# A change to a kernel

A Trainium2 kernel in raw Bass. Each change is traced through the code before it is run; then its result is given, and at the end why.

## The inputs

From the reference program:

~~~python
D_MODEL = 1024
BATCH = 1
SEQ = 256
DEPTH = 2
CHUNK = 64
LOOKBACK_CHUNKS = 8
BAND = (LOOKBACK_CHUNKS + 1) * CHUNK
N_MIXERS = 2
N_HEADS = 16
HEAD_DIM = D_MODEL // N_HEADS
MAX_REL = 128
N_REL = 2 * MAX_REL + 1
SSM_GROUP = 16
SSM_GROUPS = D_MODEL // SSM_GROUP
SSM_STATE = 64
DT_MIN = 1e-3
DT_MAX = 1e-1
N_EXPERT_GROUPS = 4
EXPERTS_PER_GROUP = 8
N_EXPERTS = N_EXPERT_GROUPS * EXPERTS_PER_GROUP
TOP_K = 2
D_EXPERT = D_MODEL // 4
RMS_EPS = 1e-6
NEG_BIG = -1e30
kernel_name = "interleaved_chunkattn_s5_hiermoe"
_drawn_inputs = setup_inputs
def setup_inputs(seed: int = 0) -> dict:
    key = jax.random.key(seed)
    ks = jax.random.split(key, 24)
    n_attn = (DEPTH + 1) // 2
    n_ssm = DEPTH // 2
    D, F = D_MODEL, D_EXPERT
    nrm = jax.random.normal
    f32 = jnp.float32
    log_step = jax.random.uniform(ks[5], (n_ssm, SSM_GROUPS), f32,
                                  float(np.log(DT_MIN)), float(np.log(DT_MAX)))
    lam_im_base = jnp.pi * jnp.arange(SSM_STATE, dtype=f32)
    return {
        "x": nrm(ks[0], (BATCH, SEQ, D), f32),
        "norm_mix": 1.0 + 0.02 * nrm(ks[1], (DEPTH, D), f32),
        "norm_ffn": 1.0 + 0.02 * nrm(ks[2], (DEPTH, D), f32),
        "norm_final": 1.0 + 0.02 * nrm(ks[3], (D,), f32),
        "attn_w_qkv": nrm(ks[4], (n_attn, D, 3 * D), f32) * D ** -0.5,
        "attn_w_o": nrm(ks[6], (n_attn, D, D), f32) * D ** -0.5,
        "attn_rel_bias": 0.1 * nrm(ks[7], (n_attn, N_HEADS, N_REL), f32),
        "ssm_lambda_re": -0.5 + 0.01 * nrm(ks[8], (n_ssm, SSM_GROUPS, SSM_STATE), f32),
        "ssm_lambda_im": lam_im_base + 0.01 * nrm(ks[9], (n_ssm, SSM_GROUPS, SSM_STATE), f32),
        "ssm_log_step": log_step,
        "ssm_b_re": nrm(ks[10], (n_ssm, SSM_GROUPS, SSM_STATE, SSM_GROUP), f32) * (2 * SSM_GROUP) ** -0.5,
        "ssm_b_im": nrm(ks[11], (n_ssm, SSM_GROUPS, SSM_STATE, SSM_GROUP), f32) * (2 * SSM_GROUP) ** -0.5,
        "ssm_c_re": nrm(ks[12], (n_ssm, SSM_GROUPS, SSM_GROUP, SSM_STATE), f32) * SSM_STATE ** -0.5,
        "ssm_c_im": nrm(ks[13], (n_ssm, SSM_GROUPS, SSM_GROUP, SSM_STATE), f32) * SSM_STATE ** -0.5,
        "ssm_d": nrm(ks[14], (n_ssm, D), f32),
        "ssm_w_out": nrm(ks[15], (n_ssm, D, 2 * D), f32) * D ** -0.5,
        "moe_w_group_router": nrm(ks[16], (DEPTH, D, N_EXPERT_GROUPS), f32) * D ** -0.5,
        "moe_b_group_router": 0.01 * nrm(ks[17], (DEPTH, N_EXPERT_GROUPS), f32),
        "moe_w_expert_router": nrm(ks[18], (DEPTH, N_EXPERT_GROUPS, D, EXPERTS_PER_GROUP), f32) * D ** -0.5,
        "moe_b_expert_router": 0.01 * nrm(ks[19], (DEPTH, N_EXPERT_GROUPS, EXPERTS_PER_GROUP), f32),
        "moe_w_gate": nrm(ks[20], (DEPTH, N_EXPERTS, D, F), f32) * D ** -0.5,
        "moe_w_up": nrm(ks[21], (DEPTH, N_EXPERTS, D, F), f32) * D ** -0.5,
        "moe_w_down": nrm(ks[22], (DEPTH, N_EXPERTS, F, D), f32) * F ** -0.5,
    }
def setup_inputs(seed=0):
    import zlib
    import numpy as np
    out = dict(_drawn_inputs(seed))
    spreads = {}
    factors = {}
    for name, (base, spread) in spreads.items():
        noise = np.random.default_rng([zlib.crc32(name.encode()), seed]).standard_normal(out[name].shape)
        drawn = base * np.exp(spread * noise) if base else spread * noise
        out[name] = __import__('jax').numpy.asarray(drawn.astype(out[name].dtype))
    for name, factor in factors.items():
        out[name] = (out[name] * factor).astype(out[name].dtype)
    return out
~~~

## The kernel

This version passes the check below. Parts that the changes do not touch are left out, as marked.

~~~python
from contextlib import ExitStack
import numpy as np
import concourse.bass as bass
from concourse import mybir
F32 = mybir.dt.float32
I32 = mybir.dt.int32
ALU = mybir.AluOpType
ACT = mybir.ActivationFunctionType
AX = mybir.AxisListType
P = 128
D = 1024
T = 256
TT = T // P
KT = D // P
H, HD = 16, 64
# ... lines 16 to 19 left out
G, GC, NS = 64, 16, 64
ST = G * NS // P
Q = 8
NK = T // Q
BLK = 4
GJ = G // BLK
JP = GJ // 2
LAGS = Q + 1
EG, EPG = 4, 8
E = EG * EPG
# ... lines 30 to 34 left out
OCT = 2 * ROUND
QS = OCT * CAP
NO = E // OCT
# ... lines 38 to 43 left out
RING = 4
# ... lines 45 to 49 left out
MAT = D * F // P
GU = 2 * MAT
GUB, HTB, DNB = 4, 7, 5
LEAD = (Q - 1) * GC
NT = Q
SPREAD = (6, 4, 2, 0)
TOE_COPIES = 6
REGROUP = (4, 5, 7, 0)
# ... lines 58 to 64 stand in the diff
        base = (nc.sbuf_base + 63) // 64 * 64
        where = [base]
# ... lines 67 to 71 left out
        def sem(name):
            return ctx.enter_context(nc.semaphore(name))
# ... lines 74 to 89 left out
        before = fixed("before", [P, P])
# ... lines 91 to 149 left out
        bbar = at("bbar", [P, 2, ST, GC], 17952)
# ... lines 151 to 153 left out
        lags = bbar[:].rearrange("p a s c -> p (a s c)")
        wbt = over("wbt", [P, 8, 2, Q, GC], xnT_at)
        stage = over("stage", [P, 4, 512], xnT_at)
        tmp = over("tmp", [P, 1024], normw_at)
        dsk = over("dsk", [P, JP, 2, GC], lam_at)
        turned = at("turned", [P, 4, 512], 15904)
# ... lines 160 to 180 left out
        ps = ctx.enter_context(nc.psum_tensor("ps", [P, 8, 512], F32))
# ... lines 182 to 197 left out
        const_turned, const_evac = sem("const_turned"), sem("const_evac")
        wb_stored, wb_loaded = sem("wb_stored"), sem("wb_loaded")
# ... lines 200 to 205 stand in the diff
            sem(n) for n in ("z_used", "xk_ready", "y_done", "gelu_done", "yT_turned", "yT_evac"))
        s_done, nmax_ready, exp_done, p_ready, pt_done, pt_evac_a = (
# ... lines 208 to 216 left out
        class MoeSems:
            def __init__(self, tag):
# ... lines 219 to 223 left out
                self.gslot_ready = sem(f"gslot_ready_{tag}")
                self.first_done = unwatched if tag.startswith("more") else sem(f"first_done_{tag}")
                self.gu_done = sem(f"gu_done_{tag}")
                self.silu_done = sem(f"silu_done_{tag}")
                self.hid_ready = sem(f"hid_ready_{tag}")
                self.hT_done = sem(f"hT_done_{tag}")
                self.hT_evac = sem(f"hT_evac_{tag}")
# ... lines 231 to 234 left out
                self.x_added = sem(f"x_added_{tag}")
# ... lines 236 to 238 left out
        spill = MoeSems("spill")
# ... lines 240 to 245 left out
        class Pass:
            def __init__(self, S, n, rounds=2, tiles=ROUND, layer=None, octet=None, buf=0):
                self.S, self.n, self.rounds, self.tiles, self.layer = S, n, rounds, tiles, layer
                self.octet, self.spill = octet, tiles == 1
                self.k = rounds * n
                self.units = 1 if self.spill else 4
                self.rows = P
                self.xg = xg_o if self.spill else xg
                self.pick = pick_o if self.spill else pick
# ... lines 255 to 263 stand in the diff
            octs = [Pass(main, NO * layer + j, layer=layer, octet=j, buf=j % 2) for j in range(NO)]
            return octs[:2] + [Pass(spill, layer, rounds=1, tiles=1, layer=layer)] + octs[2:]
        def gate_early(p):
            return p.layer == 1 and p.octet == 0
        def group_of(octet):
            return (octet + 1) % NO
        def ahead_slots(full, layer, turn):
            return 1 + layer + 2 * (full is slot_full) if turn == 1 else 0
        def landed(full, layer, s, turn):
            loads = sum(2 * NO - (s < ahead_slots(full, i, 1)) for i in range(layer))
            loads += turn + 1 - (turn >= 1 and s < ahead_slots(full, layer, 1))
# ... lines 275 to 280 stand in the diff
        class Chain:
            def __init__(self, eng, s, start=0):
# ... lines 283 to 288 left out
        def _(sp):
# ... lines 290 to 342 left out
            def gate_up(layer, e, s, half, full, rows=slice(0, MAT)):
                src = (wg, wu)[half][:, bass.ds(E * layer + e, 1), rows].rearrange("p o n -> p (o n)")
                sp.dma_start(ring[:, s, half * MAT + rows.start:half * MAT + rows.stop], src).then_inc(full, 16)
# ... lines 346 to 348 left out
            def experts(layer):
# ... lines 350 to 371 left out
                def load_behind(turn):
# ... lines 373 to 378 left out
                    sp.wait_ge(S.gu_done, k0 + turn + 1)
                    for at in ups[held:]:
                        rows = slice(MAT // 2, MAT) if at == (1, 1 + layer) else slice(0, MAT)
                        gate_up(layer, expert[at], at[1], 1, second_full[at[1]], rows)
                    if held:
                        sp.wait_ge(spill.gu_done, layer + 1)
# ... lines 385 to 387 left out
                    if turn == 2 * NO - 2 and layer == 0:
                        sp.wait_ge(main.gath_done, 4 * NO)
# ... lines 390 to 417 left out
            def load_ahead(layer):
                e = E * layer + OCT * group_of(0) + ROUND
                for half, w in enumerate((wg, wu)):
                    sp.dma_start(ahead_gu[layer][:, half * MAT:(half + 1) * MAT], w[:, e, :]).then_inc(ahead_full, 16)
                sp.dma_start(ahead_d[layer][:], wd[:, e, :]).then_inc(ahead_full, 16)
                if layer:
                    for half, w in enumerate((wg, wu)):
                        sp.dma_start(ahead_gu_next[:, half * MAT:(half + 1) * MAT], w[:, e + 1, :]).then_inc(ahead_full, 16)
            def other_windows(layer):
                most = sp.value_load(count_i[0:1, layer:layer + 1], min_val=0, max_val=T)
                R = more[layer]
                with sp.If(most > CAP):
                    sp.wait_ge(main.down_done, (2 * NO + 1) * (layer + 1))
                    with sp.Fori(0, WINDOWS - 1) as w:
                        with sp.Fori(0, NO) as it:
                            for r in range(2):
                                sp.wait_ge(R.ring_passed, 2 * NO * w + 2 * it + r + 1)
# ... lines 435 to 438 left out
                    sp.wait_ge(R.down_done, 2 * NO * (WINDOWS - 1))
# ... lines 440 to 452 left out
            def load_regrouped():
                sp.wait_ge(ms_ready, 1)
                sp.wait_ge(tr_done, 4)
                rows = a["x"][0].rearrange("(k r u) d -> r k u d", r=BLK, u=TT)
                for r in range(BLK):
                    sp.dma_start(x[NK * r:NK * (r + 1)], rows[r]).then_inc(x_loaded, 16)
# ... lines 459 to 473 left out
            sp.wait_ge(main.gu_done, 2 * NO)
            sp.wait_ge(wb_stored, 48)
# ... lines 476 to 501 left out
        def _(pool):
# ... lines 503 to 508 left out
            def weigh_rows(layer):
                dst, last = (xn, xw)[layer], 2 * RING * (layer + 1)
# ... lines 511 to 516 left out
                pool.wait_ge(mix_added, last - 2)
                weighed(1, slice(0, late))
                pool.wait_ge(mix_added, last - 1)
                weighed(0, slice(0, P)).then_inc(rows_ready, 1)
                pool.wait_ge(mix_added, last)
# ... lines 522 to 601 left out
            def chunk_outputs(pairs):
                pool.wait_ge(const_evac, 2)
                for i in pairs:
                    if i == 1:
                        pool.wait_ge(main.down_done, 2)
                    if i == 2:
                        pool.wait_ge(main.gu_done, 2)
                    lags = slice(2 * i + 1, 2 * i + 3)
                    t = tmp[:].rearrange("p (l s c) -> p l s c", l=2, c=GC)
                    cr, ci = (wC[:, 0, r].unsqueeze(1).to_broadcast([P, 2, ST, GC]) for r in range(2))
                    ar, ai = (apw[:, r, lags].unsqueeze(3).to_broadcast([P, 2, ST, GC]) for r in range(2))
                    pc(G_.tensor_tensor(wC[:, lags, 0], cr, ar, ALU.mult))
                    pc(G_.tensor_tensor(t, ci, ai, ALU.mult))
                    pc(G_.tensor_tensor(wC[:, lags, 0], wC[:, lags, 0], t, ALU.add))
                    pc(G_.tensor_tensor(wC[:, lags, 1], ci, ar, ALU.mult))
                    pc(G_.tensor_tensor(t, cr, ai, ALU.mult))
                    ins = G_.tensor_tensor(wC[:, lags, 1], wC[:, lags, 1], t, ALU.subtract)
                    pc(ins)
# ... lines 620 to 623 left out
            def chunk_inputs(i):
                mine = slice(8 * i, 8 * (i + 1))
                t = tmp[:].rearrange("p (s m c) -> p s m c", s=8, c=GC)
                br, bi = (bbar[:, r, mine].unsqueeze(2).to_broadcast([P, 8, Q, GC]) for r in range(2))
                ar, ai = (apw[:, r, 0:Q, mine].rearrange("p l s -> p s l").unsqueeze(3).to_broadcast([P, 8, Q, GC])
                          for r in range(2))
                pc(G_.tensor_tensor(wbt[:, :, 0], br, ar, ALU.mult))
                pc(G_.tensor_tensor(t, bi, ai, ALU.mult))
                pc(G_.tensor_tensor(wbt[:, :, 0], wbt[:, :, 0], t, ALU.subtract))
                pc(G_.tensor_tensor(wbt[:, :, 1], br, ai, ALU.mult))
                pc(G_.tensor_tensor(t, bi, ar, ALU.mult))
                pool.wait_ge(raw_loaded, 16 * (1 + i))
                pc(G_.tensor_tensor(dsk[:].rearrange("p j a c -> p (j a) c"), dsk[:].rearrange("p j a c -> p (j a) c"),
                                    ident[:, 0:GC].unsqueeze(1).to_broadcast([P, GJ, GC]), ALU.mult))
# ... lines 638 to 643 stand in the diff
            wc, ws, u1, u2, u3, d8 = (sc[:, j, :] for j in range(6))
            def square():
# ... lines 646 to 650 left out
            def steps():
                def turned(ap):
                    return ap.rearrange("p (b j) -> p j b", b=BLK)
                pc(G_.tensor_copy(wc.rearrange("p (j b) -> p j b", b=BLK), turned(par[:, 3, :])))
                pc(G_.tensor_copy(ws.rearrange("p (j b) -> p j b", b=BLK), turned(par[:, 4, :])))
                pc(G_.tensor_copy(d8.rearrange("p (j b) -> p j b", b=BLK), turned(par[:, 2, :])))
                for i in range(3):
                    square()
                    if i < 2:
                        pc(G_.tensor_tensor(d8, d8, d8, ALU.mult))
                G_.tensor_tensor(d8, d8, d8, ALU.mult).then_inc(tables_ready, 1)
            def tables(sizes):
                co, si = (t[:].rearrange("p j b k -> p (j b) k") for t in (cosT, sinT))
                if sizes[0] == 1:
                    pool.wait_ge(main.gu_done, 2)
                    pc(G_.memset(co[:, :, 0:1], 1.0))
                    pc(G_.memset(si[:, :, 0:1], 0.0))
                for m in sizes:
                    t = t_tmp[:, 0:ST * m].rearrange("p (s m) -> p s m", m=m)
                    wcb = wc.unsqueeze(2).to_broadcast([P, ST, m])
                    wsb = ws.unsqueeze(2).to_broadcast([P, ST, m])
                    c0, s0 = co[:, :, 0:m], si[:, :, 0:m]
                    c1, s1 = co[:, :, m:2 * m], si[:, :, m:2 * m]
                    pc(G_.tensor_tensor(c1, c0, wcb, ALU.mult))
                    pc(G_.tensor_tensor(s1, s0, wcb, ALU.mult))
                    pc(G_.tensor_tensor(t, s0, wsb, ALU.mult))
                    pc(G_.tensor_tensor(c1, c1, t, ALU.subtract))
                    pc(G_.tensor_tensor(t, c0, wsb, ALU.mult))
                    pc(G_.tensor_tensor(s1, s1, t, ALU.add))
                    square()
                if 2 * sizes[-1] == NK:
                    G_.tensor_copy(u1, wc).then_inc(tables_ready, 1)
# ... lines 683 to 700 left out
            load_skip(0)
            discrete_inputs()
# ... lines 703 to 719 stand in the diff
            G_.memset(decayT[:, :, :, 0:1], 0.0).then_inc(tables_ready, 1)
            pool.wait_ge(rows_ready, 3)
            for l in (5, 3, 1):
                G_.memset(toe(l, slice(0, GC * (Q - 1 - l))), 0.0)
# ... lines 724 to 730 left out
            pool.wait_ge(main.x_added, 4 * (2 * NO - 1) + 2)
# ... lines 732 to 734 left out
        def _(act):
# ... lines 736 to 739 left out
            def square_rows():
                act.wait_ge(main.x_added, 4 * (2 * NO - 1) + 2)
                for tt in range(TT):
                    nc.scalar.activation(xn[:, tt, 512:D], x[:, tt, 0:512], ACT.Square, accum_out=small[:, 7, tt:tt + 1])
                act.wait_ge(main.x_added, 4 * (2 * NO - 1) + 3)
# ... lines 745 to 783 left out
            def evac_pT(hp):
                act.wait_ge(pt_done, hp + 1)
                nc.scalar.copy(pT[:], ps[:, 5:7, 0:3 * P]).then_inc(pt_evac_a, 1)
            def evac_o(hp):
                act.wait_ge(o_done, hp + 1)
                rows = ps[:, 7, 0:T].rearrange("p (t q) -> p t q", t=TT)[:, :, ::-1].rearrange("p t (k r u) -> p u r t k", r=BLK, u=TT)
# ... lines 790 to 812 left out
            def take_gathered(p, us):
                for u in us:
                    if u < p.units:
# ... lines 816 to 819 left out
                        else:
                            nc.scalar.copy(xg[:, 2 * u:2 * u + 2, :], ps[:, DNB + u % 2, :].rearrange("p (c s) -> p c s", c=2))\
                              .then_inc(p.S.xg_evac, 1)
            def take_first(p):
                for u in range(4):
                    r, half = divmod(u, 2)
                    act.wait_ge(p.S.gath_done, 4 * p.n + u + 1)
                    nc.scalar.copy(xg[:, 4 * half:4 * half + 4, P * r:P * (r + 1)],
                                   ps[:, DNB + u % 2, :].rearrange("p (c s) -> p c s", c=4)).then_inc(p.S.xg_evac, 1)
                act.wait_ge(p.S.turn_done, p.n + 1)
                nc.scalar.copy(p.pickT[:], ps[:, 0, :].rearrange("p (r t) -> p r t", r=p.rounds)).then_inc(p.S.pt_evac, 1)
            def take_turned(p):
# ... lines 832 to 854 stand in the diff
                    early = r == p.rounds - 1 and gate_early(p)
                    if after and r == p.rounds - 1:
                        take_gathered(after, (0, 1))
# ... lines 858 to 863 stand in the diff
                            act.wait_ge(after.S.gu_done, after.k + 1)
                            nc.scalar.activation(sg[:, 0, 0:F // ROUND], ps[:, GUB, 0:F // ROUND], ACT.Silu)\
# ... lines 866 to 875 stand in the diff
                        act.wait_ge(disc_ready, 5)
                    if p.spill:
                        for h in (0, 1):
                            part = slice(CAP * h, CAP * (h + 1))
                            ins = nc.scalar.activation(y_sb[part, r, 256 * h:256 * (h + 1)], ps[part, DNB, 0:256], ACT.Copy,
                                                       scale=gslot_o[part, 0:1])
                        ins.then_inc(S.yh_done, 1)
                    else:
                        nc.scalar.activation(y_sb[:, r, 0:512], ps[:, DNB, :], ACT.Copy,
                                             scale=p.gslot[:, r:r + 1]).then_inc(S.yh_done, 1)
                if after and not early:
# ... lines 887 to 890 left out
            def layer_moe(layer):
                nc.scalar.activation(sg[:, 0, 0:1], ones[:, 0:1], ACT.Sqrt)
                for g in range(4):
                    tt, half = divmod(g, 2)
# ... lines 895 to 912 left out
                with act.If(most > CAP):
# ... lines 914 to 918 left out
                    act.wait_ge(more[layer].x_added, 4 + 4 * NO * (WINDOWS - 1))
# ... lines 920 to 926 left out
            def take_outputs(h):
                dst = yT[:].rearrange("p (b f) (u r k) -> p f r u b k", f=2, u=TT, r=BLK)[:, h]
                for b in range(2):
                    act.wait_ge(yT_turned, 2 * h + b + 1)
                    src = ps[:, BANK[4 + 2 * h + b], :].rearrange("p (r u b k) -> p r u b k", r=2, u=TT, b=BLK)
                    for r in range(2):
                        ins = nc.scalar.copy(dst[:, 2 * b + r], src[:, r])
                    ins.then_inc(yT_evac, 1)
            layer_moe(0)
            def copy_down(l):
                down = GC * (Q - 1 - l)
                step = P if l == 7 else 64 if l == 3 else 32
                for r0 in range(0, P - down, step):
                    nc.scalar.copy(toe(l, slice(r0 + down, r0 + down + step)), lags[r0:r0 + step]).then_inc(u_evac_a, 1)
# ... lines 941 to 947 stand in the diff
            norm_root(2)
            def take_spread(some):
                for i in some:
                    act.wait_ge(toe_done, i + 1)
                    nc.scalar.copy(toe(SPREAD[i // 2])[:, 512 * (i % 2):512 * (i % 2 + 1)], ps[:, BANK[4 + i % 4], :]).then_inc(u_evac_a, 1)
# ... lines 953 to 955 left out
            for h in range(2):
                act.wait_ge(in_done, 2 * h + 1)
                nc.scalar.copy(s_in[:, 4 * h:4 * h + 2].rearrange("p j r a s -> p (j r a s)"), ps[:, BANK[4 + 2 * h], :])\
# ... lines 959 to 975 left out
        def _(dve):
# ... lines 977 to 1213 left out
            def take_gslot(p):
                dve.wait_ge(p.S.turn_done, p.n + 1)
                if p.spill:
                    V.tensor_copy(gslot_o[:], ps[:, HTB, 256:257]).then_inc(p.S.gslot_ready, 1)
                    return
                for h in range(ROUND):
                    part = slice(CAP * h, CAP * (h + 1))
                    V.tensor_copy(gslot[part, :], ps[part, HTB, 256 + h:256 + h + OCT + ROUND + 1:OCT + ROUND]).then_inc(p.S.gslot_ready, 1)
            def add_combined(p, units):
                order = (0, 2, 1, 3) if p.closes(p.rounds - 1) else range(4)
                for u in units:
# ... lines 1225 to 1230 left out
                    V.tensor_tensor(xs, xs, add, ALU.add).then_inc(p.S.x_added, 1)
            def hidden(p, r, wide):
                dve.wait_ge(p.S.silu_done, p.k + r + 1)
                V.tensor_tensor(hid[:, r, 0:wide], sg[:, r, 0:wide], ps[:, GUB, wide:2 * wide], ALU.mult).then_inc(p.S.hid_ready, 1)
            def moe_dve(p, after, next_pick=None):
                S = p.S
# ... lines 1237 to 1254 stand in the diff
                        add_combined(p, (0, 2))
                    dve.wait_ge(S.down_done, p.downs(r) + p.closes(r))
                    if r == 1 and (p.layer, p.octet) == (0, 0):
                        dve.wait_ge(disc_ready, 5)
                    if p.spill:
                        for h in (2, 3):
                            part = slice(CAP * h, CAP * (h + 1))
                            ins = V.tensor_scalar(y_sb[part, r, 256 * h:256 * (h + 1)], ps[part, DNB, 0:256], gslot_o[part, 0:1],
# ... lines 1263 to 1274 left out
                dve.wait_ge(S.x_added, S.x0 + 4 * p.n + 4)
            def place_factors():
                dve.wait_ge(main.gath_done, 4 * NO)
# ... lines 1278 to 1283 left out
            def take_constants():
                dve.wait_ge(const_turned, 2)
                V.tensor_copy(par[:], ps[:, HTB, 0:5 * ST].rearrange("p (j s) -> p j s", j=5)).then_inc(const_evac, 1)
                dve.wait_ge(const_turned, 3)
                for r in range(2):
                    for half in range(2):
                        for g2 in range(2):
                            part = slice(NS * g2, NS * (g2 + 1))
                            src = ps[part, 2 * r + half, :].rearrange("p (s g c) -> p s g c", g=2, c=GC)[:, :, g2, :]
                            rows = slice(16 * half, 16 * (half + 1))
                            if r == 0:
                                ins = V.tensor_copy(wC[part, 0, 0, rows], src)
# ... lines 1296 to 1316 stand in the diff
                passes = layer_passes(layer)
                routing(layer, passes[0], group_of(0))
# ... lines 1319 to 1321 left out
                for p, after in zip(passes, passes[1:] + [None]):
                    later = [q for q in passes if not (p.spill or q.spill) and q.octet == p.octet + 1]
                    moe_dve(p, after, later[0] if later else None)
                with dve.If(most > CAP):
# ... lines 1326 to 1328 left out
                    dve.sem_inc(W.x_added, 4)
# ... lines 1330 to 1435 left out
        def _(pe):
            mm = nc.tensor.matmul
            def turn_first():
                for g in range(4):
                    tt, half = divmod(g, 2)
# ... lines 1441 to 1449 left out
            def turn_rows(layer):
                for g in range(4):
                    tt, half = divmod(g, 2)
# ... lines 1453 to 1456 left out
            def keep_warm(bank, n):
                for _ in range(n):
                    mm(ps[:, bank, :], ones[:], ident.unsqueeze(1).to_broadcast([P, 4, P]), start=True, stop=True)
# ... lines 1460 to 1482 left out
            def scores(hp):
# ... lines 1484 to 1486 left out
                for h in range(2):
                    rows = slice(HD * h, HD * (h + 1))
# ... lines 1489 to 1502 left out
            def mix(hp):
# ... lines 1504 to 1507 left out
                for h in range(2):
                    rows = slice(HD * h, HD * (h + 1))
# ... lines 1510 to 1564 left out
            def router(layer):
                pe.wait_ge(disc_ready, 1)
                for tt in range(TT):
                    pe.wait_ge(tr_evac, 4 * (layer + 1) + 2 * (tt + 1))
                    for kt in range(KT):
                        ins = mm(ps[:, 5, tt * NR:(tt + 1) * NR], xnT[:, kt, tt * P:(tt + 1) * P], router_w[:, layer, kt, :],
                                 start=(kt == 0), stop=(kt == KT - 1))
                ins.then_inc(logit_done, 1)
                keep_warm(6, WARM["choice"][layer])
                pe.wait_ge(sel_ready, layer + 1)
                mm(ps[:, 3, 0:E], before[:], sel[:, 0, :], start=True, stop=True)
                mm(ps[:, 3, E:2 * E], before[:], sel[:, 1, :], start=True, stop=False)
                mm(ps[:, 3, E:2 * E], ones[:], sel[:, 0, :], start=False, stop=True).then_inc(rank_done, 1)
                mm(ps[:, HTB, 0:E], ones[:], sel[:, 0, :], start=True, stop=False)
# ... lines 1579 to 1585 stand in the diff
                    if u >= 2:
                        pe.wait_ge(p.S.xg_evac, 4 * p.n + u - 1)
                    if p.spill:
                        cs, n, cols = range(KT), CAP, pick_o
                    else:
                        cs, n, cols = range(2 * u, 2 * u + 2), QS, pick
# ... lines 1592 to 1597 stand in the diff
                                         pick[:, tt, part].rearrange("p e s -> p (e s)"), start=(tt == 0), stop=(tt == TT - 1))
                                continue
                            moving = pick_o[:, tt, 0] if p.spill else pick[:, tt].rearrange("p e s -> p (e s)")
                            ins = mm(ps[:, DNB + u % 2, i_c * n:(i_c + 1) * n], xn[:, tt, c * P:(c + 1) * P], moving,
                                     start=(tt == 0), stop=(tt == TT - 1))
                    ins.then_inc(p.S.gath_done, 1)
# ... lines 1604 to 1607 left out
            def turn_pick(p, bank=GUB):
                rows = slice(0, p.rows)
# ... lines 1610 to 1625 left out
            def turn_constants():
# ... lines 1627 to 1629 left out
                for j, src in enumerate((4, 1, 2, 9, 8)):
                    ins = nc.tensor.transpose(ps[:, HTB, j * ST:(j + 1) * ST], disc[:, src, :], ident[0:ST, 0:ST])
# ... lines 1632 to 1637 left out
            def turn_chunk_inputs(bank):
                for st in range(8):
                    for r in range(2):
# ... lines 1641 to 1655 stand in the diff
                    for b in blocks:
                        for tt in range(TT):
                            half = 256 * (TT - 1 - tt)
                            ins = mm(ps[32 * b:32 * (b + 1), REGROUP[r], half:half + 256], ident[here, here],
                                     x[here, tt, 256 * b:256 * (b + 1)], start=True, stop=True, tile_position=(NK * r, 32 * b))
                    if done:
                        ins.then_inc(done, 1)
            def spread(some):
                for i in some:
# ... lines 1665 to 1667 left out
                    mm(ps[:, BANK[4 + i % 4], :], ident_pad[:, GC * l:GC * l + P],
                       lags[:, 512 * (i % 2):512 * (i % 2 + 1)], start=True, stop=True).then_inc(toe_done, 1)
            def block_gate_up(done):
# ... lines 1671 to 1677 left out
                ins.then_inc(done, 1)
            def moe_pe(p, before_p, after, passed=None):
                S, rows = p.S, slice(0, p.rows)
                def loaded(r, full):
# ... lines 1682 to 1687 left out
                    if kept:
                        pe.wait_ge(ahead_full, (80, 192)[p.layer])
                        if full is slot_full or (p.layer and full is down_full):
# ... lines 1691 to 1693 left out
                def gate_ahead(q):
                    for s in range(ROUND):
                        pe.wait_ge(slot_full[s], landed(slot_full, q.layer, s, 2 * q.octet))
                    for c in range(KT):
                        for h in range(ROUND):
# ... lines 1699 to 1706 stand in the diff
                            w = ring[:, h, 0:GU]
                            if h == 0 and p.layer is not None and (p.octet, r) == (0, 1):
                                w = ahead_gu[p.layer]
                            if h == 1 and p.layer == 1 and not p.spill and (p.octet, r) == (0, 1):
                                w = ahead_gu_next
                            w = w[:, half * MAT + F * c:half * MAT + F * (c + 1)]
                            if p.layer is not None and (p.octet, r, h) == (0, 1, 1 + p.layer) and (half == 0 or c < KT // 2):
                                w = extra[:, half * MAT + F * c:half * MAT + F * (c + 1)]
                            if half == 0 and p.layer is not None and p.octet == 0:
                                if (p.layer, r, h) == (1, 0, 0):
                                    w = first_gate[:, F * c:F * (c + 1)]
                                if (p.layer, r, h) == (1, 1, RING - 1):
                                    w = ring[:, 0, F * c:F * (c + 1)]
                                if (p.layer, r, h) == (0, 1, 2):
                                    w = sixth[:, F * c:F * (c + 1)]
                            ins = mm(ps[CAP * h:CAP * (h + 1), GUB, F * half:F * (half + 1)],
                                     p.xg[:, c, CAP * (ROUND * r + h):CAP * (ROUND * r + h + 1)], w,
                                     start=(c == 0), stop=(c == KT - 1), tile_position=(0, CAP * h))
                    ins.then_inc(done, 1)
                def turn_hidden(r):
                    pe.wait_ge(S.hid_ready, p.k + r + 1)
# ... lines 1728 to 1736 left out
                def down_product(r):
                    pe.wait_ge(S.hT_evac, p.k + r + 1)
# ... lines 1739 to 1765 left out
                def combine(r, units=range(4)):
                    if p.spill:
                        for tt in range(TT):
                            for h in range(ROUND):
                                part = slice(CAP * h, CAP * (h + 1))
                                ins = mm(ps[:, h, 256 * tt:256 * (tt + 1)], p.pickT[part, 0, tt * P:(tt + 1) * P],
                                         y_sb[part, 0, 256 * h:256 * (h + 1)], start=True, stop=True, tile_position=(CAP * h, 0))
                                if tt:
                                    ins.then_inc(S.comb_done, 1)
                        return
                    for u in units:
                        tt, b = divmod(u, 2)
                        ins = mm(ps[:, u, :], p.pickT[rows, r, tt * P:(tt + 1) * P], y_sb[rows, r, 512 * b:512 * (b + 1)],
                                 start=(r == 0), stop=(r == p.rounds - 1))
                        if r == p.rounds - 1:
                            ins.then_inc(S.comb_done, 1)
                opens = p.layer is not None and p.octet == 0
# ... lines 1783 to 1787 left out
                for r in range(p.rounds):
                    final = r == p.rounds - 1
                    if r:
# ... lines 1791 to 1803 stand in the diff
                    if r:
                        pe.wait_ge(S.yh_done, p.k + r)
                        pe.wait_ge(S.yl_done, p.k + r)
                        if before_p:
# ... lines 1808 to 1825 stand in the diff
                        pe.wait_ge(count_ready, p.layer + 1)
# ... lines 1827 to 1853 stand in the diff
                    down_product(r)
                    if early:
                        pe.wait_ge(after.S.pt_evac, after.n + 1)
                        gate_ahead(after)
                    if r == 0:
                        if opens:
                            pe.wait_ge(S.pt_evac, p.n + 1)
                            if p.layer == 0:
# ... lines 1862 to 1869 stand in the diff
                    turn_pick(after)
                if p.layer == 0 and p.closes(p.rounds - 1):
                    pe.wait_ge(S.x_added, 4 * p.n + 2)
# ... lines 1873 to 1875 left out
                combine(p.rounds - 1, (1, 3) if p.closes(p.rounds - 1) else range(4))
# ... lines 1877 to 1894 left out
            def windows(layer):
                with nc.body(f"pe_windows_{layer}", valid_engines=[pe.engine], parent=branch_at[layer]):
                    W = more[layer]
                    pe.wait_ge(main.x_added, 4 * NO * (layer + 1))
                    pe.sem_inc(W.ring_passed, 1)
                    with pe.Fori(0, WINDOWS - 1) as w:
                        with pe.Fori(0, NO) as it:
                            p = Pass(W, NO * w + it)
                            pe.wait_ge(W.x_added, 4 * p.n + 4)
                            moe_start(p)
                            moe_pe(p, None, None, W.ring_passed)
                    if layer == 0:
                        pe.wait_ge(W.x_added, 4 + 4 * NO * (WINDOWS - 1))
# ... lines 1908 to 1910 left out
            pe.wait_ge(main.x_added, 4 * NO)
# ... lines 1912 to 1929 left out
            for j in range(GJ):
                if j % 4 == 0:
                    pe.wait_ge(u_evac_d, 2 + j // 4)
                for b in range(BLK):
                    st = JP * (b % 2) + j // 2
# ... lines 1935 to 1958 left out
            def earlier_chunks(h):
                for r in range(2):
                    pe.wait_ge(xk_ready, 2 * h + r + 1)
                    for i in range(JP // 2):
                        for b in range(BLK):
                            for par_g in range(2):
                                jp = JP // 2 * h + i
                                st = JP * b + jp
                                rows = slice(NS * par_g, NS * (par_g + 1))
# ... lines 1968 to 1978 left out
            def unit(i, h, first=False, last=False):
                s, tt = divmod(i, TT)
                if first:
                    pe.wait_ge(slot_full[s], landed(slot_full, 0, s, 2 * NO - 1) + 32)
# ... lines 1983 to 2031 left out
~~~

## The check

Each version is built for the chip and then run in the instruction-level simulator with its race detector on. The run must end, and the outputs must be finite and agree with the reference within bounds. A version can fail by a data race, a semaphore race, a deadlock, NaN or inf, wrong values, a read of memory that it has not written, or a refusal by the build. The simulator fills memory that was never written with NaN and refuses most reads of bytes that still belong to an earlier tile.

## Change 1, to the kernel above

~~~diff
--- before.py
+++ after.py
@@ -58,7 +58,7 @@
 BANK = (0, 4, 5, 7, 1, 2, 3, 6)
 EARLY_SPREAD = 3
 FIRST_HEADS = 4
-WARM = {"start": 2, "choice": (5, 3), "ranks": 1, "regrouping": 1, "last lags": 4}
+WARM = {"start": 2, "choice": (5, 3), "ranks": 1, "regrouping": 1, "last up": 4}
 def trunk_program(nc, a, out):
     ctx = ExitStack()
     with ctx:
@@ -200,6 +200,7 @@
         maps_loaded, regrouped = sem("maps_loaded"), sem("regrouped")
         toe_done = sem("toe_done")
         tab_ready, tab_turned, tab_evac = (sem(n) for n in ("tab_ready", "tab_turned", "tab_evac"))
+        lags_done, lags_evac = sem("lags_done"), sem("lags_evac")
         sixth_full, u_turned, u_evac_a, u_evac_d = (sem(n) for n in ("sixth_full", "u_turned", "u_evac_a", "u_evac_d"))
         in_done, in_evac_a, in_evac_d, in_turned = (sem(n) for n in ("in_done", "in_evac_a", "in_evac_d", "in_turned"))
         z_used, xk_ready, y_done, gelu_done, yT_turned, yT_evac = (
@@ -255,9 +256,12 @@
                 self.pickT = pickT_o if self.spill else pickT[buf]
                 self.gslot = gslot_o if self.spill else gslot
                 self.gslots = 1 if self.spill else ROUND
-                self.table = None if self.spill else (None, 1, 2, 3)[octet or 0]
             def closes(self, r):
                 return self.octet == NO - 1 and r == 1
+            def piece(self, r):
+                if self.layer or self.layer is None or r:
+                    return None
+                return 1 if self.spill else (None, 0, 2, 3)[self.octet]
             def downs(self, r):
                 return self.k + r + 1 + (self.layer if self.octet is not None else 0)
         def layer_passes(layer):
@@ -275,6 +279,10 @@
             return 16 * loads + (64 + 32 * layer if full is slot_full else 16 * (s == 0))
         def toe(l, part=slice(0, P)):
             return ring[part, l // 2, GU + D * (l % 2):GU + D * (l % 2 + 1)]
+        def lag_places(p):
+            if p.spill:
+                return ps[:, GUB, 0:JP * GC], ps[:, HTB, 384:384 + JP * GC]
+            return ps[:, DNB, 0:JP * GC], ps[:, DNB + 1, 0:JP * GC]
         norms = [a["norm_mix"][0], a["norm_ffn"][0], a["norm_mix"][1], a["norm_ffn"][1], a["norm_final"]]
         out_rows = out[0].rearrange("(k r u) d -> u r k d", r=BLK, u=TT)
         block = ctx.enter_context(nc.Block())
@@ -638,6 +646,7 @@
                 G_.tensor_tensor(wbt[:, :, 1], wbt[:, :, 1], t, ALU.add).then_inc(tab_ready, 1)
                 pool.wait_ge(tab_ready, i + 1)
             def store_inputs(i):
+                pool.wait_ge(lags_evac, i + 1)
                 pool.wait_ge(tab_evac, 2 * (i + 1))
                 load_skip(i + 1)
                 pool.dma_start(wb_dram[:, i, :], turned[:].rearrange("p b n -> p (b n)")).then_inc(wb_stored, 16)
@@ -703,17 +712,17 @@
             powers()
             pool.wait_ge(main.first_done, 2)
             chunk_inputs(0)
-            chunk_outputs((0, 1))
+            chunk_outputs((0,))
             store_inputs(0)
             chunk_inputs(1)
-            chunk_outputs((2,))
-            steps()
-            tables((1, 2, 4, 8))
+            chunk_outputs((1, 2))
             store_inputs(1)
             chunk_inputs(2)
-            tables((16,))
+            steps()
+            tables((1, 2))
             store_inputs(2)
             chunk_inputs(3)
+            tables((4, 8, 16))
             pool.wait_ge(wb_stored, 48)
             chunk_outputs((3,))
             pc(G_.tensor_copy(decayT[:].rearrange("p j b k -> p (j b) k"), d8.unsqueeze(2).to_broadcast([P, ST, NK])))
@@ -832,23 +841,17 @@
                 act.wait_ge(p.S.turn_done, p.n + 1)
                 nc.scalar.copy(p.pickT[0:p.rows], ps[0:p.rows, GUB, 0:p.rounds * T].rearrange("p (r t) -> p r t", r=p.rounds))\
                   .then_inc(p.S.pt_evac, 1)
-            def take_table(n):
-                act.wait_ge(tab_turned, n)
+            def take_table(i):
+                if i in (1, 2):
+                    act.wait_ge(wb_stored, 16 * i)
+                act.wait_ge(tab_turned, i + 1)
                 for b in (2, 3):
-                    ins = nc.scalar.copy(turned[:, b], ps[:, b, :])
+                    ins = nc.scalar.copy((turned, stage)[i == 3][:, b], ps[:, b, :])
                 ins.then_inc(tab_evac, 1)
             def moe_act(p, after):
                 S = p.S
                 slots = CAP if p.spill else P
                 for r in range(p.rounds):
-                    if r == 0 and p.layer == 0 and p.table == 3:
-                        act.wait_ge(wb_stored, 16 * 2)
-                        take_table(3)
-                    if p.layer == 0 and p.closes(r):
-                        act.wait_ge(tab_turned, 5)
-                        for b in range(4):
-                            ins = nc.scalar.copy(stage[:, b], ps[:, b, :])
-                        ins.then_inc(tab_evac, 1)
                     if not p.spill:
                         act.wait_ge(S.gu_done, p.k + r + 1)
                         nc.scalar.activation(sg[:, r, :], ps[:, GUB, 0:F], ACT.Silu).then_inc(S.silu_done, 1)
@@ -858,6 +861,8 @@
                     act.wait_ge(S.hT_done, p.k + r + 1)
                     nc.scalar.copy(hidT[:, r, :, 0:slots], ps[:, HTB, 0:FT * slots].rearrange("p (j s) -> p j s", j=FT))\
                       .then_inc(S.hT_evac, 1)
+                    if p.piece(r) is not None:
+                        take_table(p.piece(r))
                     if after and r == p.rounds - 1:
                         take_gathered(after, (2, 3))
                         if after.spill:
@@ -866,10 +871,6 @@
                               .then_inc(after.S.silu_done, 1)
                     if early:
                         take_turned(after)
-                    if r == 0 and p.layer == 0 and p.table and p.table < 3:
-                        if p.table == 2:
-                            act.wait_ge(wb_stored, 16 * 1)
-                        take_table(p.table)
                     act.wait_ge(S.down_done, p.downs(r))
                     act.wait_ge(S.gslot_ready, p.gslots * (p.n + 1))
                     if r == 1 and (p.layer, p.octet) == (0, 0):
@@ -941,7 +942,7 @@
             act.wait_ge(main.x_added, 4 * (NO - 1) + 2)
             chunk_squares(0)
             act.wait_ge(main.down_done, 2 * NO + 1)
-            act.wait_ge(tab_evac, 8)
+            act.wait_ge(lags_evac, 4)
             copy_down(5)
             act.wait_ge(main.x_added, 4 * NO)
             chunk_squares(1)
@@ -1237,18 +1238,15 @@
                 if next_pick:
                     make_pick(next_pick, group_of(next_pick.octet))
                 for r in range(p.rounds):
-                    if r == 0 and p.layer == 0 and p.table == 3:
-                        take_table(3, (DNB, DNB + 1))
-                    if r == 1 and p.layer == 0 and p.octet == NO - 1:
-                        take_lags(3, (DNB, DNB + 1))
+                    if p.layer == 0 and p.closes(r):
                         place_factors()
                     if not p.spill:
                         hidden(p, r, F)
                     if after and after.spill and r == p.rounds - 1:
                         hidden(after, 0, F // ROUND)
-                    if r == 0 and p.layer == 0:
-                        if p.table and p.table < 3:
-                            take_table(p.table, (GUB, HTB))
+                    if p.piece(r) is not None:
+                        take_lags(p)
+                        take_table(p.piece(r))
                     if r == 0:
                         dve.wait_ge(S.gslot_ready, p.gslots * (p.n + 1))
                     if p.closes(r):
@@ -1296,21 +1294,20 @@
                             else:
                                 ins = V.tensor_scalar(wC[part, 0, 1, rows], src, -1.0, None, ALU.mult)
                 ins.then_inc(const_evac, 1)
-            def take_lags(i, banks):
+            def take_lags(p):
+                i = p.piece(0)
+                dve.wait_ge(lags_done, i + 1)
+                for par_g, at_lags in enumerate(lag_places(p)):
+                    ins = V.tensor_tensor(bbar[:, par_g, JP * i:JP * (i + 1), :],
+                                          at_lags.rearrange("p (j c) -> p j c", c=GC), dsk[:, :, par_g, :], ALU.add)
+                ins.then_inc(lags_evac, 1)
+            def take_table(i):
+                if i in (1, 2):
+                    dve.wait_ge(wb_stored, 16 * i)
                 dve.wait_ge(tab_turned, i + 1)
-                for par_g, bank in enumerate(banks):
-                    ins = V.tensor_tensor(bbar[:, par_g, JP * i:JP * (i + 1), :],
-                                          ps[:, bank, 0:JP * GC].rearrange("p (j c) -> p j c", c=GC), dsk[:, :, par_g, :], ALU.add)
+                for b in range(2):
+                    ins = V.tensor_copy((turned, stage)[i == 3][:, b], ps[:, b, :])
                 ins.then_inc(tab_evac, 1)
-            def take_table(n, banks):
-                if n == 2:
-                    dve.wait_ge(wb_stored, 16 * 1)
-                elif n == 3:
-                    dve.wait_ge(wb_stored, 16 * 2)
-                dve.wait_ge(tab_turned, n)
-                for b in range(2):
-                    V.tensor_copy(turned[:, b], ps[:, b, :])
-                take_lags(n - 1, banks)
             def layer_moe(layer):
                 i = 2 * layer + 1
                 norm(i, first=1)
@@ -1579,7 +1576,7 @@
                 mm(ps[:, HTB, 0:E], ones[:], sel[:, 1, :], start=False, stop=True).then_inc(rank_done, 1)
                 keep_warm(6, WARM["ranks"])
                 pe.wait_ge(xn_ready, 4 * layer + 4)
-            def gather(p, us, halves=False):
+            def gather(p, us, halves=False, beside=None):
                 for u in us:
                     if u >= p.units:
                         continue
@@ -1592,6 +1589,8 @@
                     if halves:
                         cs, n, part = range(4 * (u % 2), 4 * (u % 2) + 4), P, slice(ROUND * (u // 2), ROUND * (u // 2 + 1))
                     for i_c, c in enumerate(cs):
+                        if beside:
+                            lag_products(beside, (2 * c, 2 * c + 1))
                         for tt in range(TT):
                             if halves:
                                 ins = mm(ps[:, DNB + u % 2, i_c * n:(i_c + 1) * n], xn[:, tt, c * P:(c + 1) * P],
@@ -1641,15 +1640,16 @@
                         ins = nc.tensor.transpose(ps[:, bank + st // 2, (2 * (st % 2) + r) * P:(2 * (st % 2) + r + 1) * P],
                                                   wbt[:, st, r].rearrange("p m c -> p (m c)"), ident)
                 ins.then_inc(tab_turned, 1)
-            def lag_products(i, banks):
-                pe.wait_ge(tab_ready, i + 1)
-                for st in range(JP):
+            def lag_products(p, sts):
+                i = p.piece(0)
+                for st in sts:
                     for r in range(2):
-                        for par_g, bank in enumerate(banks):
+                        for par_g, at_lags in enumerate(lag_places(p)):
                             rows = slice(NS * par_g, NS * (par_g + 1))
-                            ins = mm(ps[:, bank, GC * st:GC * (st + 1)], wbt[rows, st, r].rearrange("p m c -> p (m c)"),
+                            ins = mm(at_lags[:, GC * st:GC * (st + 1)], wbt[rows, st, r].rearrange("p m c -> p (m c)"),
                                      wC[rows, 0, r, JP * i + st, :], start=(r == 0), stop=(r == 1), tile_position=(NS * par_g, 0))
-                return ins
+                    if st == JP - 1:
+                        ins.then_inc(lags_done, 1)
             def regroup(blocks, done=None):
                 for r in range(BLK):
                     here = slice(NK * r, NK * (r + 1))
@@ -1699,8 +1699,10 @@
                             ins = mm(ps[CAP * h:CAP * (h + 1), GUB, 0:F], q.xg[:, c, CAP * h:CAP * (h + 1)],
                                      ring[:, h, F * c:F * (c + 1)], start=(c == 0), stop=(c == KT - 1), tile_position=(0, CAP * h))
                     ins.then_inc(q.S.first_done, 1)
-                def gate_up(r, half, done):
+                def gate_up(r, half, done, beside=None):
                     for c in range(KT):
+                        if beside:
+                            lag_products(beside, (c,))
                         if opens and (r, half, c) == (0, 0, KT // 2):
                             pe.wait_ge(S.xg_evac, 4 * p.n + 2)
                         for h in range(p.tiles):
@@ -1791,13 +1793,12 @@
                         pe.wait_ge(S.hid_ready, p.k + r)
                         if opens:
                             pe.wait_ge(S.xg_evac, 4 * p.n + 4)
-                    if r == 1 and p.layer == 0 and p.octet == NO - 1:
+                    sums_first = p.layer == 0 and p.closes(r)
+                    if sums_first:
                         pe.wait_ge(S.yh_done, p.k + r)
                         pe.wait_ge(S.yl_done, p.k + r)
-                        keep_warm(GUB, WARM["last lags"])
-                        lag_products(3, (DNB, DNB + 1)).then_inc(tab_turned, 1)
                         pe.wait_ge(before_p.S.x_added, 4 * before_p.n + 4)
-                        turn_chunk_inputs(0)
+                        combine(r - 1)
                     if not p.spill and not (r == 0 and before_p and gate_early(before_p)):
                         loaded(r, slot_full)
                         gate_up(r, 0, S.first_done)
@@ -1808,18 +1809,21 @@
                             pe.wait_ge(before_p.S.x_added, 4 * before_p.n + 4)
                         elif passed:
                             pe.wait_ge(S.x_added, 4 * p.n + 4)
-                        if p.layer == 0 and not p.table:
+                        if p.layer == 0 and p.octet == 0:
                             pe.wait_ge(const_evac, 2)
-                        if p.layer == 0 and p.closes(r):
-                            pe.wait_ge(tab_evac, 8)
-                        combine(r - 1)
+                        if sums_first:
+                            keep_warm(DNB, WARM["last up"])
+                        else:
+                            combine(r - 1)
                     elif before_p:
                         pe.wait_ge(before_p.S.yh_done, before_p.k + before_p.rounds)
                         pe.wait_ge(before_p.S.yl_done, before_p.k + before_p.rounds)
-                    if r == 0 and p.layer == 0 and p.table == 3:
-                        lag_products(2, (DNB, DNB + 1))
-                        pe.wait_ge(before_p.S.x_added, 4 * before_p.n + 4)
-                        turn_chunk_inputs(0)
+                    table = p.piece(r) is not None
+                    if table and p.spill:
+                        pe.wait_ge(S.hid_ready, p.k + 1)
+                        pe.wait_ge(S.gslot_ready, p.gslots * (p.n + 1))
+                    if table:
+                        pe.wait_ge(tab_ready, p.piece(r) + 1)
                     if r == 0 and opens:
                         gather(p, (2, 3), halves=True)
                         picked(p)
@@ -1827,27 +1831,25 @@
                         turn_pick(p, 0)
                     if not p.spill:
                         loaded(r, second_full)
-                        gate_up(r, 1, S.gu_done)
+                        gate_up(r, 1, S.gu_done, p if table else None)
                     if final and after:
                         picked(after)
-                        gather(after, (0, 1))
+                        gather(after, (0, 1), beside=p if table else None)
+                    if table:
+                        pe.wait_ge(before_p.S.x_added, 4 * before_p.n + 4)
+                        turn_chunk_inputs(0)
                     if r == 0:
                         pe.wait_ge(S.gslot_ready, p.gslots * (p.n + 1))
+                    if table and p.spill:
+                        pe.wait_ge(lags_evac, p.piece(r) + 1)
                     turn_hidden(r)
                     if final and after:
                         gather(after, (2, 3))
                         pe.wait_ge(after.S.xg_evac, after.units * (after.n + 1))
                         if after.spill:
                             block_gate_up(after.S.gu_done)
-                    if r == 0 and p.layer == 0 and p.table and p.table < 3:
-                        pe.wait_ge(before_p.S.x_added, 4 * before_p.n + 4)
-                        pe.wait_ge(S.hT_evac, p.k + 1)
-                        lag_products(p.table - 1, (GUB, HTB))
-                        turn_chunk_inputs(0)
-                    if r == 0 and p.layer == 0 and p.table == 3:
-                        pe.wait_ge(tab_evac, 6)
-                    if r == 1 and p.layer == 0 and p.octet == NO - 1:
-                        pe.wait_ge(tab_evac, 8)
+                    if table:
+                        pe.wait_ge(lags_evac, p.piece(r) + 1)
                     early = final and gate_early(p)
                     if early:
                         turn_pick(after)
@@ -1862,8 +1864,8 @@
                                 turn_constants()
                         if p.spill:
                             pe.wait_ge(before_p.S.x_added, 4 * before_p.n + 4)
-                        if p.layer == 0 and p.table:
-                            pe.wait_ge(tab_evac, 2 * p.table)
+                        if table:
+                            pe.wait_ge(tab_evac, 2 * p.piece(r) + 2)
                 if after and not early:
                     if after.spill:
                         pe.wait_ge(after.S.hid_ready, after.k + 1)
~~~

### Trace

1. Hunks in order.
   - `WARM` key renamed to "last up".
   - Semaphores `lags_done` and `lags_evac` added.
   - `Pass.table` replaced by `piece(r)`; `lag_places(p)` added.
   - Pool: `store_inputs` also waits `lags_evac`; `chunk_outputs`, `steps` and `tables` reordered.
   - Scalar: `take_table(i)` now runs after the `hT_evac` copy and writes `turned` or `stage`; the separate final copy is gone; `copy_down(5)` waits `lags_evac` 4.
   - Vector: `take_lags(p)` and `take_table(i)` split.
   - Tensor: `gather` and `gate_up` interleave `lag_products`; `turn_chunk_inputs(0)` runs before `turn_hidden`; `combine(0)` of the closing octet moves ahead of its gate products; `keep_warm` goes to `DNB`.

2. Sizes. P=128, GJ=16, JP=8, KT=8, E=32. The spill's four 32-row parts give ROUND=4, CAP=32, OCT=8, NO=4. Layer 0 runs octets 0, 1, spill, 2, 3, with pieces None, 0, 1, 2, 3 at r=0. `self.layer or self.layer is None or r` gives None for layer 1, for windows and for r=1. Layer 0 is falsy, so it passes through.

3. Is every lag formed once? Main passes call `lag_products(beside, (c,))` for c=0..7, so st=0..7. The spill's `gather(after, (0, 1), beside=p)` has c=0,1 then 2,3, with pairs (0,1),(2,3),(4,5),(6,7). `if st == JP - 1` gives one `lags_done` per piece, on the last product. Four in total, matching `i + 1`.

4. Can the interleaving break an accumulation? `start=True` clears bits over the whole bank in the written quadrants. In a main pass the lags go to `DNB` and `DNB + 1` while `gate_up` accumulates in `GUB`. In the spill the lags go to `GUB` and `HTB` while `gather` accumulates in `DNB`/`DNB + 1`. Inside a lag bank, the r=0 and r=1 products of one st are adjacent within that bank, and earlier columns are finished. The row tiles (0 and 64) always target different banks, which the PSUM row-tile rule needs. Groups stay intact.

5. Are the main lag banks free? Piece 0 starts after `before_p.S.yh_done` and `yl_done`, so octet 0's `DNB` and `DNB + 1` reads ended. Octet 1's gathered rows left under `xg_evac, after.units * (after.n + 1)`. Piece 2 follows the spill with the same waits at `before_p.rounds` = 1. `down_product(0)` overwrites the banks only after `lags_evac, p.piece(r) + 1`.

6. Are the spill's places free? `GUB` held the spill's up product, read by `hidden`; `hid_ready, p.k + 1` closes that and the Silu read before it. `HTB` column 256 is read by `take_gslot`; `gslot_ready` closes it. `turn_pick(after)` also put the spill's transposed pick in `GUB`, copied by `take_turned` on ScalarE; neither of those waits covers it. Ordinary octets write `GUB` with `gate_up(0, 0)` straight after the same sequence, and no printed line there waits `pt_evac`, so such a wait would have to stand in lines 1783 to 1787, before the round loop. Whether it also covers the spill is not shown. This stays an open risk. `turn_hidden` rewrites `HTB` only after `lags_evac` 2.

7. Banks 0 to 3. `turn_chunk_inputs(0)` waits `before_p.S.x_added`, so VectorE has read the previous sums. VectorE copies banks 0,1 and ScalarE banks 2,3; separate banks. PE waits `tab_evac, 2 * p.piece(r) + 2` before round 1's `combine(0)`. For octet 3 that is 8, before `sums_first` issues `combine(r - 1)`. The two rounds stay one group: start at r=0, stop at r=1. y rows are ready through `yh_done` and `yl_done`.

8. `keep_warm(DNB, ...)` overwrites bank `DNB` in octet 3 round 1. Round 0's y reads are covered by the `yh_done` wait, the closing pass gathers nothing, and the later down product overwrites it. No reader sees it.

9. SBUF reuse. `turned` is rewritten for pieces 1 and 2 after `wb_stored` 16 and 32 on both engines. Piece 3 writes `stage`, which shares its 8192 bytes with `wbt`. Does that destroy wbt early? `tab_turned` 4 sits on the last transpose; the lags for piece 3 precede it and matmuls complete in program order. Pool's last `wbt` write precedes `tab_ready` 4, and `chunk_outputs((3,))` and `tables` do not touch it. Safe.

10. `bbar` and `dsk`. `take_lags` overwrites chunk i, which Pool has read before `tab_ready` i+1. The skip reload comes after `lags_evac` i+1 in `store_inputs`, and `chunk_inputs(i + 1)` rewrites `wbt` after both `lags_evac` and `tab_evac`. `copy_down(5)` reads `lags` after `lags_evac` 4.

11. Counts of `tab_evac`: two per piece, eight in total, as before. Can one engine run ahead? PE waits for both increments before the next piece, so 2, 4, 6, 8 each have one meaning. `tab_turned` now ends at 4 instead of 5; the printed waits ask at most `i + 1`.

12. Deadlock, octet 1. Pool gives `tab_ready` 1 after `first_done` 2, from octet 0. PE then runs gate_up, transposes and turn_hidden. VectorE does `hidden`, `take_lags`, `take_table`; ScalarE reaches `take_table` after `hT_done`. Everything they need has been issued.
    Spill: PE issues lags inside gather, the transposes, then waits `lags_evac` 2 from VectorE. VectorE's `take_table(1)` needs `wb_stored` 16, whose store was issued before `tab_ready` 2. ScalarE's `take_table(1)` precedes `take_gathered(after, (2, 3))`, which PE awaits only afterwards.
    Octet 2: `wb_stored` 32 is issued before `tab_ready` 3.
    Octet 3: Pool's `store_inputs(2)` needs `tab_evac` 6 from octet 2. No cycle.

13. Pool order. `chunk_outputs((1, 2))` keeps its `down_done` 2 and `gu_done` 2 waits. `steps` precedes `tables((1, 2))`, which keeps `gu_done` 2; `(4, 8, 16)` continues the doubling and ends at 2*16 = NK = 32. `tables_ready` increments stay in the order d8, u1, decay. Full placement of `t_tmp` is left out; Pool uses it serially.

14. Operands. The lag add has one PSUM input and one SBUF input, legal on VectorE. The `HTB` slice 384:512 ends at the bank end. PE reads `wC` lag 0 after its `const_evac` 2 wait in octet 0, round 1.

15. Weighing. No printed line gives a certain fault. The riskiest new access is the spill's lag write into `GUB` against ScalarE's `take_turned` read, resting on an unseen wait that octets 1 to 3 need as well; a failure there would be a data race. The other new accesses have closing lines, chiefly `lags_evac` and `tab_evac`. The forecast is a pass.

Verdict before the run: it passes the check (chance of passing: 77 in 100).

### Result

The version passed the check. It also gave the right result on a Trainium2 chip.

## Why change 1 passed

A near version failed with a data race:

~~~text
PsumBankConflict: PSUM bank conflict (core 0): PE WRITE(ps) and the earlier DVE READ(ps) both use PSUM bank 7, partitions 0-31, and nothing orders them: the earlier instruction is DVE instruction #221 and engine PE is only synchronized with DVE instructions through #220.
Prior Instruction I-3021 : DVE TensorCopy wait:S[turn_done_spill]>=1 out=[dt.float32@gslot_o_78_set:[[1, 128], [1, 1]]] in=[dt.float32@ps_set+3840:[[4096, 128], [1, 1]]]  update:S[gslot_ready_spill]++1
[cut]
~~~

From that version to this one:

~~~diff
--- before.py
+++ after.py
@@ -1822,4 +1822,5 @@
                     if table and p.spill:
                         pe.wait_ge(S.hid_ready, p.k + 1)
+                        pe.wait_ge(S.gslot_ready, p.gslots * (p.n + 1))
                     if table:
                         pe.wait_ge(tab_ready, p.piece(r) + 1)
@@ -1835,13 +1836,12 @@
                         picked(after)
                         gather(after, (0, 1), beside=p if table else None)
-                    if table and not p.spill:
+                    if table:
                         pe.wait_ge(before_p.S.x_added, 4 * before_p.n + 4)
                         turn_chunk_inputs(0)
                     if r == 0:
                         pe.wait_ge(S.gslot_ready, p.gslots * (p.n + 1))
+                    if table and p.spill:
+                        pe.wait_ge(lags_evac, p.piece(r) + 1)
                     turn_hidden(r)
-                    if table and p.spill:
-                        pe.wait_ge(before_p.S.x_added, 4 * before_p.n + 4)
-                        turn_chunk_inputs(0)
                     if final and after:
                         gather(after, (2, 3))
~~~

The easiest place to break is the spill's lag write into bank `HTB` (7). `lag_places` puts one half at `ps[:, HTB, 384:384 + JP * GC]`, while VectorE's `take_gslot` reads `ps[:, HTB, 256:257]`. The columns are disjoint, but the bank and quadrants are shared. The Trainium skill's PSUM page says two engines must be kept apart by bank × quadrant, and the message applies the same rule.

The passing version issues `pe.wait_ge(S.gslot_ready, p.gslots * (p.n + 1))` under `if table and p.spill:`, ahead of `gather(after, (0, 1), beside=p ...)`, which issues the products. For the spill in layer 0 that value is 1.

The near version lacked this early wait. It had `hid_ready`, but the only printed `gslot_ready` wait followed the gather. Its message names DVE #221 reading `ps_set+3840`, which is 7·512 + 256, with update `gslot_ready_spill`, and says PE is ordered only through #220. The PE write is not named; in the printed lines only the spill's lag products write bank 7 before that late `gslot_ready` wait.

Two other things differ. The spill's `turn_chunk_inputs(0)` moves ahead of `turn_hidden`, and a new wait on `lags_evac` before `turn_hidden` keeps the hidden transposes out of bank 7 while `take_lags` reads it. Whether the absence of that wait alone would fail was not run.

The trace in hindsight. The forecast was right. Step 6 decided it: "`HTB` column 256 is read by `take_gslot`; `gslot_ready` closes it" is the pair in the near version's message.

Step 7 is false for one piece: "before round 1's `combine(0)`". The spill has `rounds=1`; its `tab_evac` wait of 4 stands before its own only combine. The protection is the same.

Step 6 rested on left-out lines for `take_turned` in `GUB`. The pass settles that the checker found the spill's `GUB` write ordered, though not by which line. Step 15 called that the riskiest access; the near version shows the demonstrated risk was `HTB`. The missing cycle in step 12 is confirmed by the completed run.

To carry over. When products are moved earlier into spare columns of a PSUM bank, list every other engine's read or write of that bank and quadrant, small copies included, and check that a wait that covers each, directly or through another engine, stands before the first moved write.
